# A change to a kernel

A Trainium2 kernel in raw Bass. Each change is traced through the code before it is run; then its result is given, and at the end why.

## The inputs

From the reference program:

~~~python
D_MODEL = 2048
BATCH = 1
SEQ = 512
DEPTH = 1
DEC_BATCH = 1
DEC_SEQ = 64
PAST_LEN = 128
CHUNK = 64
N_META = 16
HEAD_DIM = 64
MIX_WIDTH = D_MODEL
FOX_WIDTH = MIX_WIDTH // 2
SWA_WIDTH = MIX_WIDTH - FOX_WIDTH
N_FOX_HEADS = FOX_WIDTH // HEAD_DIM
N_SWA_HEADS = SWA_WIDTH // HEAD_DIM
N_SWA_KV = N_SWA_HEADS // 4
SWA_GROUP = N_SWA_HEADS // N_SWA_KV
SWA_KV_WIDTH = N_SWA_KV * HEAD_DIM
WINDOW = 128
WINDOW_CHUNKS = WINDOW // CHUNK
N_BUCKETS = 32
MAX_DISTANCE = 128
Q_BLOCK = 128
ALPHA = (2 * DEPTH) ** 0.25
BETA = (8 * DEPTH) ** -0.25
LN_EPS = 1e-5
NEG = -1e30
SCALE = HEAD_DIM ** -0.5
SPLIT_SIZES = (FOX_WIDTH, FOX_WIDTH, FOX_WIDTH, FOX_WIDTH, N_FOX_HEADS,
               SWA_WIDTH, SWA_KV_WIDTH, SWA_KV_WIDTH, SWA_WIDTH)
IN_COLS = sum(SPLIT_SIZES)
kernel_name = "hybrid_fox_swa_streaming_step"
_drawn_inputs = setup_inputs
def setup_inputs(seed: int = 0) -> dict:
    key = jax.random.key(seed)
    ks = jax.random.split(key, 16)
    swa_len = min(WINDOW, PAST_LEN)
    f32 = jnp.float32
    return {
        "x_prompt": jax.random.normal(ks[0], (BATCH, SEQ, D_MODEL), f32),
        "x_sample": jax.random.normal(ks[1], (DEC_BATCH, DEC_SEQ, D_MODEL), f32),
        "cache_fox_k": jax.random.normal(ks[2], (DEPTH, DEC_BATCH, PAST_LEN, N_FOX_HEADS, HEAD_DIM), f32),
        "cache_fox_v": jax.random.normal(ks[3], (DEPTH, DEC_BATCH, PAST_LEN, N_FOX_HEADS, HEAD_DIM), f32),
        "cache_fox_logf": jax.nn.log_sigmoid(2.0 + jax.random.normal(ks[4], (DEPTH, DEC_BATCH, PAST_LEN, N_FOX_HEADS), f32)),
        "cache_swa_k": jax.random.normal(ks[5], (DEPTH, DEC_BATCH, swa_len, N_SWA_KV, HEAD_DIM), f32),
        "cache_swa_v": jax.random.normal(ks[6], (DEPTH, DEC_BATCH, swa_len, N_SWA_KV, HEAD_DIM), f32),
        "meta_tokens": jax.random.normal(ks[7], (N_META, D_MODEL), f32),
        "w_in": jax.random.normal(ks[8], (DEPTH, D_MODEL, IN_COLS), f32) * D_MODEL ** -0.5,
        "b_forget": 2.0 + 0.5 * jax.random.normal(ks[9], (DEPTH, N_FOX_HEADS), f32),
        "swa_sinks": 0.5 * jax.random.normal(ks[10], (DEPTH, N_SWA_HEADS), f32),
        "rel_bias": 0.1 * jax.random.normal(ks[11], (N_BUCKETS, N_SWA_HEADS), f32),
        "w_out": jax.random.normal(ks[12], (DEPTH, MIX_WIDTH, D_MODEL), f32) * (MIX_WIDTH ** -0.5 * BETA),
        "ln_g": 1.0 + 0.05 * jax.random.normal(ks[13], (DEPTH, D_MODEL), f32),
        "ln_b": 0.02 * jax.random.normal(ks[14], (DEPTH, D_MODEL), f32),
    }
def setup_inputs(seed=0):
    import zlib
    import numpy as np
    out = dict(_drawn_inputs(seed))
    spreads = {}
    factors = {'cache_fox_k': 4.382,
     'cache_fox_v': 3.027,
     'cache_fox_logf': 8.0,
     'swa_sinks': 52.661,
     'rel_bias': 24.237,
     'ln_b': 2.793}
    for name, (base, spread) in spreads.items():
        noise = np.random.default_rng([zlib.crc32(name.encode()), seed]).standard_normal(out[name].shape)
        drawn = base * np.exp(spread * noise) if base else spread * noise
        out[name] = __import__('jax').numpy.asarray(drawn.astype(out[name].dtype))
    for name, factor in factors.items():
        out[name] = (out[name] * factor).astype(out[name].dtype)
    return out
~~~

## The kernel

This version passes the check below. Parts that the changes do not touch are left out, as marked.

~~~python
from contextlib import ExitStack
import numpy as np
import concourse.bass as bass
from concourse import mybir
F32 = mybir.dt.float32
F32R = mybir.dt.float32r
ALU = mybir.AluOpType
ACT = mybir.ActivationFunctionType
AX = mybir.AxisListType.X
P = 128
D_MODEL = 2048
SEQ, DEC_SEQ, PAST, N_META = 512, 64, 128, 16
HD, CHUNK = 64, 64
N_HEADS = 16
WINDOW = 128
N_BUCKETS, MAX_DISTANCE = 32, 128
SCALE = HD ** -0.5
# ... lines 18 to 20 left out
KO = D_MODEL // P
TOK = N_META + SEQ + DEC_SEQ
NQ = SEQ + DEC_SEQ
NEW = N_META + SEQ
C_LEN = NEW + PAST + DEC_SEQ
C_SAMPLE = NEW
KEYS = NEW + DEC_SEQ + PAST
FOX_PAIRS = SWA_PAIRS = N_HEADS // 2
# ... lines 29 to 39 left out
SLOTS = 4
# ... lines 41 to 47 left out
UNITS = [(index, head) for index in range(5) for head in range(2)]
QTILE = [3, 2, 1, 0, 4]
# ... lines 50 to 63 left out
class Fox:
    PIECES = 12
    @staticmethod
    def base(g):
        return 12 * g
    @staticmethod
    def first(u):
        return 2 * u if u < 2 else u + 2
    @staticmethod
    def keys(tile):
        return N_META + P * (tile + 1) if tile < 4 else PAST + DEC_SEQ
# ... lines 75 to 78 left out
    def blocks(tile):
# ... lines 80 to 90 left out
class Swa:
    PIECES = 10
    @staticmethod
    def base(g):
        return 10 * g + 2 * FOX_PAIRS
    @staticmethod
    def first(u):
        return u
    @staticmethod
    def keys(tile):
        return {0: N_META + P, 4: PAST + DEC_SEQ}.get(tile, 2 * P)
# ... lines 102 to 105 left out
    def blocks(tile):
# ... lines 107 to 112 left out
    def bias_parts(tile):
        if tile == 4:
            return [(0, DEC_SEQ, PAST), (DEC_SEQ, PAST, 0)]
        return [(0, Swa.keys(tile), 2 * P - Swa.keys(tile))]
    @staticmethod
    def value_blocks():
        return ([(0, N_META)] + [(N_META + P * j, P) for j in range(3)], [(N_META + 3 * P, P), (NEW, DEC_SEQ)])
    @staticmethod
    def value_copies():
        return (N_META, 0, 1, 0, 0), (P, 1, 3, 0, 1), (P, 4, 1, 1, 0), (DEC_SEQ, V_NEW, 1, 1, 1)
class Stretch:
    def __init__(self, tiles, n0, own=None, pair=None, kv=None, kind=None, g=None, kvs=None,
                 turn_before=None, keep=False, first=False, final=False):
        self.tiles, self.n0, self.own, self.pair, self.kv = tiles, n0, own, pair, kv
        self.kind, self.g, self.kvs = kind, g, kvs
        self.turn_before, self.keep, self.first, self.final = turn_before, keep, first, final
        self.steps = OUT_STEPS if final else STEPS * len(tiles)
        self.depth = 1 if final else 2
        if final:
            score, turn, value = [[u + c for u in range(10)] for c in (1, 3, 5)]
        elif self.steps >= 32:
            score = [min(2 * u + 2, u + 9) for u in range(10)]
            turn, value = [[x + c for x in score] for c in (4, 7)]
        else:
            score = [u + 1 for u in range(10)]
            turn, value = [[min(u + c, self.steps - 1) for u in range(10)] for c in (4, 7)]
        self.score_at, self.turn_at, self.value_at = score, turn, value
        self.out_at = None if kind is None or keep else value[-1] + 2
        self.before_at = 0 if final else 2
        self.v_at = None
        if "v" in tiles:
            self.v_at = value[-1] + 3 if kind else 20
        self.begin = 2 * STEPS if first else 0
        self.end = max(self.steps, (self.out_at or 0) + 1)
    def at(self, plan, s):
        return [u for u in range(10) if self.kind and plan[u] == s]
    def bank(self, k, h):
        return 2 + h if self.first and k == 1 else h
    def score_bank(self, p):
# ... lines 152 to 161 stand in the diff
    with ctx:
        place = [(nc.sbuf_base + 63) // 64 * 64]
        def sb(name, shape, dt, at=None):
            size = int(np.prod(shape[1:])) * 4
            if at is None:
                at = place[0]
                place[0] += (size + 31) // 32 * 32
            return nc.alloc_sbuf_tensor_at(name, shape, dt, offset=at)
        def sem(name):
            return ctx.enter_context(nc.semaphore(name))
        xh_at = place[0]
        xh = sb("xh", [P, KO, TOK], F32R)
        xl = sb("xl", [P, KO, TOK], F32R)
        mix_parts = sb("mix_parts", [P, KO, 2 * NQ], F32R, at=xh_at)
        LOW = SEQ + 2 * DEC_SEQ
        w_raw_at = place[0]
        w_raw = [sb(f"w_raw{i}", [P, W_LEN], F32) for i in range(2)]
        wh = [sb(f"wh{i}", [P, W_LEN], F32R) for i in range(2)]
# ... lines 180 to 216 stand in the diff
        gate_terms = sb("gate_terms", [N_HEADS, 5, TOK], F32, at=gates_at)
        z, e, u1, wk, az = (gate_terms[:, i, :] for i in range(5))
        cT = sb("cT", [N_HEADS, C_LEN], F32, at=gates_at + 5 * TOK * 4)
        ones = cbc[0:16, 0, 0:TOK]
        lfT = kT[0:16, :]
        more_at, norm_at = attention_at, attention_at + 4 * 4 * W_LEN
        wh += [sb(f"wh{2 + i}", [P, W_LEN], F32R, at=more_at + 2 * i * 4 * W_LEN) for i in range(2)]
        wl += [sb(f"wl{2 + i}", [P, W_LEN], F32R, at=more_at + (2 * i + 1) * 4 * W_LEN) for i in range(2)]
        stats = sb("stats", [P, MT, NT, 6], F32, at=norm_at)
        moments = sb("moments", [P, MT, 2], F32, at=norm_at + 512)
        rstd = sb("rstd", [P, 2, MT], F32, at=norm_at + 576)
        eps = sb("eps", [P, 1], F32, at=norm_at + 640)
        sample_high = sb("sample_high", [P, 512], F32, at=norm_at + 704)
        gain = sb("gain", [P, D_MODEL], F32, at=w_raw_at)
        shift = sb("shift", [P, D_MODEL], F32, at=w_raw_at + 4 * W_LEN)
        ps = ctx.enter_context(nc.psum_tensor("ps", [P, 8, 512], F32))
# ... lines 233 to 235 left out
        rel_copies = nc.dram_tensor("rel_copies", [N_HEADS, P, REL], F32, kind="Internal").ap()
        x_loaded = [sem(f"x_loaded{i}") for i in range(X_PARTS)]
        wff_loaded, small_loaded = sem("wff_loaded"), sem("small_loaded")
        wff_high, wff_low = sem("wff_high"), sem("wff_low")
        w_half_loaded = [sem(f"w_half_loaded{i}") for i in range(4)]
        w_loaded = [sem("w_loaded0"), sem("w_loaded1")]
        x_high, x_low = sem("x_high"), sem("x_low")
        w_high, w_low = sem("w_high"), sem("w_low")
        projected = [sem("projected0"), sem("projected1")]
        evacuated = [sem("evacuated0"), sem("evacuated1")]
        gates_joined = sem("gates_joined")
        gates_summed, gate_step, gate_exp = sem("gates_summed"), sem("gate_step"), sem("gate_exp")
        c_ready, c_stored, cq_turned, cq_ready = (sem(n) for n in ("c_ready", "c_stored", "cq_turned", "cq_ready"))
        lf_stored = sem("lf_stored")
        bias_made, bias_stored, bias_copied = sem("bias_made"), sem("bias_stored"), sem("bias_copied")
        constants, ones_made = sem("constants"), sem("ones_made")
        zeros, bias_masked = sem("zeros"), sem("bias_masked")
        row_terms_loaded = sem("row_terms_loaded")
        k_cached, v_cached = sem("k_cached"), sem("v_cached")
        q_high, k_split = sem("q_high"), sem("k_split")
        kc_high, kc_split = sem("kc_high"), sem("kc_split")
        k_stored, v_stored, kept_stored = sem("k_stored"), sem("v_stored"), sem("kept_stored")
# ... lines 258 to 268 stand in the diff
        out_tile_done = sem("out_tile_done")
        out_summed, residual, stat_done = sem("out_summed"), sem("residual"), sem("stat_done")
        moments_ready, root_ready, rstd_ready, eps_ready, centred, normed = (
            sem(n) for n in ("moments_ready", "root_ready", "rstd_ready", "eps_ready", "centred", "normed"))
        sample_joined, sample_added = sem("sample_joined"), sem("sample_added")
        y_stored = sem("y_stored")
        pool_passed = sem("pool_passed")
        def whole(engine, run):
            run(Stretch("vgqk", 0, own=Fox, pair=0, kv=0, first=True))
            with engine.Fori(1, FOX_PAIRS) as g:
                run(Stretch("vgqk", 4 * g, own=Fox, pair=g, kv=g, kind=Fox, g=g - 1, kvs=g))
            for m in range(2):
                first, n0 = FOX_PAIRS + 4 * m, 4 * FOX_PAIRS + 10 * m
                run(Stretch("vgqk", n0, own=Swa, pair=first, kv=FOX_PAIRS + m, kind=Swa if m else Fox,
                            g=first - 1, kvs=FOX_PAIRS + m, turn_before=first - 2 if m else None, keep=True))
                with engine.Fori(first + 1, first + 4) as g:
                    run(Stretch("gq", 2 * g + (n0 + 2 - 2 * first), own=Swa, pair=g, kind=Swa, g=g - 1,
                                kvs=FOX_PAIRS + m + 1, turn_before=g - 2, keep=True))
# ... lines 287 to 297 left out
        def head_rows(head):
            return slice(HD * head, HD * head + HD)
# ... lines 300 to 318 left out
        def _(sp):
            sp.dma_start(wff, w_ff).then_inc(wff_loaded, 16)
            for what, i in opening:
                if what == "x":
                    sp.dma_start(x_raw[:, x_part(i), :], xT[:, x_part(i), :]).then_inc(x_loaded[i], 16)
                else:
                    slot, a = w_part(i)
                    sp.dma_start(w_raw[slot][:, a], w_all[slot, :, a]).then_inc(w_half_loaded[i], 16)
                if what == "x" and i == 1:
                    for dst, src in ((bf[:], b_f), (lfc, lf_cache), (relT, rel),
                                     (sink[:], sinks.partition_broadcast(P))):
                        sp.dma_start(dst, src).then_inc(small_loaded, 16)
            def load_weights(n, slot, halves):
                sp.wait_ge(w_high, halves)
                sp.wait_ge(w_low, halves)
                sp.dma_start(w_raw[slot][:], w_all[bass.ds(n, 1)].rearrange("a p n -> p (a n)")
                             ).then_inc(w_loaded[slot], 16)
# ... lines 336 to 340 left out
            for i, (dst, src) in enumerate(((gain, ln_g), (shift, ln_b))):
                sp.wait_ge(w_high, 2 * (W_TILES - 1 + i))
                sp.wait_ge(w_low, 2 * (W_TILES - 1 + i))
                sp.dma_start(dst[:], src.partition_broadcast(P)).then_inc(norm_loaded, 16)
# ... lines 345 to 352 left out
        def _(pool):
            pool.dma_start(kept_k, keep_k).then_inc(kept_stored, 16)
            pool.dma_start(kept_v, keep_v).then_inc(kept_stored, 16)
            nc.gpsimd.memset(ident[:], 0.0).then_inc(constants, 1)
# ... lines 357 to 362 left out
            nc.gpsimd.memset(q2[:, 2 * NQ:].bitcast(F32), 0.0).then_inc(zeros, 1)
            nc.gpsimd.memset(pt_meta[:], 0.0).then_inc(zeros, 1)
            nc.gpsimd.memset(v_nat[:, 4:6, :], 0.0).then_inc(zeros, 1)
            nc.gpsimd.memset(cq[:], 0.0).then_inc(zeros, 1)
            pool.wait_ge(constants, 4)
            pool.wait_ge(zeros, 4)
            nc.gpsimd.memset(k_low[HD:P, 0, :].bitcast(F32), 0.0).then_inc(zeros, 1)
            pool.wait_ge(zeros, 5)
            nc.gpsimd.memset(k_low[0:HD, 1, :].bitcast(F32), 0.0).then_inc(zeros, 1)
            pool.wait_ge(zeros, 6)
# ... lines 373 to 379 left out
            def load_bias(g):
                for i, (a, b, lo, hi) in enumerate(((0, CHUNK, 0, 3 * CHUNK), (CHUNK, P, CHUNK, 2 * P))):
                    base = rel_copies[bass.ds(2 * g - 2 * FOX_PAIRS, 2), a, P - 1 - a + lo:P - a + lo]
                    src = bass.AP(tensor=base.tensor, offset=base.offset,
                                  ap=[[REL - 1, b - a], [P * REL, 2], [1, hi - lo]])
                    pool.dma_start(bias[a:b, :, lo:hi], src).then_inc(row_terms_loaded, 16)
            def run(st):
                g, kv = st.pair, st.kv
                before = st.kind is not None
                if st.own is Swa and st.kind is Fox:
                    pool.dma_start(rel_copies, rel_rows.rearrange("h (o n) -> h o n", o=1)
                                   .broadcast_to([N_HEADS, P, REL])).then_inc(bias_copied, 16)
                    pool.wait_ge(bias_copied, 16)
                if kv is not None:
                    for h in range(2):
                        pool.wait_ge(evacuated[h], st.n0 + 1)
                    row = (kv if st.own is Fox else kv - FOX_PAIRS) * P
                    out = fvT if st.own is Fox else svT
                    pool.sem_inc(pool_passed, 1)
                    pool.dma_start(out[bass.ds(row, P), :], vT[:]).then_inc(v_stored, 16)
                if st.own is Fox:
                    pool.wait_ge(c_stored, 16)
                    if before:
                        pool.wait_ge(score_read, Fox.base(g))
                    pool.sem_inc(pool_passed, 1)
                    for head in range(2):
                        pool.dma_start(cbc[:, head, :], c_rows[bass.ds(2 * g + head, 1), :]
                                       .rearrange("a n -> (a n)").partition_broadcast(P)
                                       ).then_inc(row_terms_loaded, 16)
                if st.own is Swa:
                    pool.wait_ge(score_read, Swa.base(g))
                    pool.sem_inc(pool_passed, 1)
                    if st.kind is Fox:
# ... lines 413 to 417 left out
                if kv is not None:
                    if before:
                        pool.wait_ge(scored, st.kind.base(st.g) + st.kind.PIECES)
                    pool.sem_inc(pool_passed, 1)
# ... lines 422 to 428 stand in the diff
                    for h in range(2):
                        pool.wait_ge(evacuated[h], st.n0 + len(st.tiles))
                    out = fkT if st.own is Fox else skT
# ... lines 432 to 438 stand in the diff
                    pool.wait_ge(mix_low, over if m == 0 else KO)
                src = x_p[m * P:(m + 1) * P, :] if m < 4 else x_s
                pool.dma_start(rows[row_range(m), m, :], src).then_inc(rows_loaded, 16)
            for s, n in ((v_stored, KV_SETS), (k_stored, KV_SETS), (kept_stored, 2), (lf_stored, 1)):
                pool.wait_ge(s, 16 * n)
        @block.scalar
        def _(act):
            def weights_high(n, slot, half, free=None):
                raw = slot % 2
                if half == 0:
                    act.wait_ge(w_loaded[raw], 8 * (n - raw))
                    if free is not None:
                        act.wait_ge(*free)
                a = half * (W_LEN // 2)
                nc.scalar.activation(wh[slot][:, a:a + W_LEN // 2], w_raw[raw][:, a:a + W_LEN // 2],
                                     ACT.Copy).then_inc(w_high, 1)
            def evacuate(st, k, h):
                tile, n = st.tiles[k], st.n0 + k
                act.wait_ge(projected[h], n + 1)
                first, width = span(tile, h)
                src = ps[:, st.bank(k, h), 0:width]
                if tile == "g":
                    if h == 1:
                        act.wait_ge(evacuated[0], n + 1)
                    nc.scalar.activation(g_tmp[:], src, ACT.Tanh, scale=0.5).then_inc(silu_tanh, 1)
                elif tile == "q":
                    for head in range(2):
                        r = head_rows(head)
                        at = head * NQ + first - N_META
                        ins = nc.scalar.activation(q2[r, at:at + width], ps[r, st.bank(k, h), 0:width], ACT.Copy,
                                                   scale=SCALE)
                    ins.then_inc(q_high, 1)
                else:
# ... lines 472 to 481 left out
                    nc.scalar.activation(dst[:, first:first + width], src, ACT.Copy).then_inc(evacuated[h], 1)
            def cached_high(st):
                act.wait_ge(k_cached, 16 * st.kv + 16)
                for head in range(2):
                    for to in (head_rows(0), head_rows(1)):
                        ins = nc.scalar.activation(k2[to, head, TOK:], kc[head_rows(head), :], ACT.Copy)
                ins.then_inc(kc_high, 1)
            def probabilities(st, u):
                index, head = UNITS[u]
                tile, slot, n = QTILE[index], u % 5, 10 * st.g + u + 1
                act.wait_ge(max_ready, n)
                t = tb[:, u % SLOTS, 0:st.kind.keys(tile)]
                nc.scalar.activation(t, t, ACT.Exp, bias=neg_max[:, slot:slot + 1],
                                     accum_out=total[:, slot:slot + 1]).then_inc(exp_done, 1)
                if st.kind is Swa:
                    nc.scalar.activation(sink_exp[:, slot:slot + 1], sink_pair[:, head:head + 1], ACT.Exp,
# ... lines 498 to 505 stand in the diff
                    bank = st.turn_bank(p)
# ... lines 507 to 527 stand in the diff
                    if what == "x":
                        act.wait_ge(x_loaded[i], 16)
                        nc.scalar.activation(xh[:, x_part(i), :], x_raw[:, x_part(i), :], ACT.Copy
                                             ).then_inc(x_high, 1)
                    else:
                        slot, a = w_part(i)
# ... lines 534 to 539 stand in the diff
                weights_high(2, 0, 1)
                evacuate(st, 1, 0)
            def gates():
                act.wait_ge(gates_summed, 1)
                for h in range(2):
                    half = slice(h * (TOK // 2), (h + 1) * (TOK // 2))
                    ins = nc.scalar.activation(e[:, half], ps[32:48, O_BANK + h, 0:TOK // 2], ACT.Copy)
                ins.then_inc(gates_joined, 1)
                act.wait_ge(gate_step, 2)
                nc.scalar.activation(e, az, ACT.Exp, scale=-1.0).then_inc(gate_exp, 1)
                act.wait_ge(gate_step, 3)
                nc.scalar.activation(az, u1, ACT.Ln).then_inc(gate_exp, 1)
            def mixed_high(ko):
                act.wait_ge(gated, 2 * ko + 2)
                nc.scalar.activation(mix_parts[:, ko, 0:NQ], mixT[:, ko, 0:NQ], ACT.Copy).then_inc(mix_high, 1)
            def run(st):
                if st.final:
# ... lines 557 to 559 left out
                for s in range(st.begin, st.end + 1):
# ... lines 561 to 566 left out
                        n = st.n0 + k
                        weights_high(n + 1, (k + 1) % 2, r // 4,
                                     (projected[1], n))
                    for u in st.at(st.score_at, s - 1):
# ... lines 571 to 578 stand in the diff
                        out_split(weights_high, s)
                        for ko in mixed_at(s):
                            mixed_high(ko)
            whole(act, run)
            def join_sample(summed, bank):
                act.wait_ge(out_summed, summed)
                nc.scalar.activation(sample_high[P - DEC_SEQ:, :], ps[0:DEC_SEQ, bank, :], ACT.Copy
# ... lines 586 to 607 left out
        def _(dve):
# ... lines 609 to 613 left out
            def silu(st, k, h):
                dve.wait_ge(silu_tanh, 2 * st.pair + h + 1)
                nc.vector.scalar_tensor_tensor(out=at_pair(st.pair, h * (NQ // 2), NQ // 2), in0=g_tmp[:],
                                               scalar=1.0, in1=ps[:, st.bank(k, h), 0:NQ // 2], op0=ALU.add,
                                               op1=ALU.mult).then_inc(evacuated[h], 1)
            def low_parts(st, k, h):
                first, width = span(st.tiles[k], h)
                if st.tiles[k] == "q":
                    first -= N_META
                    dve.wait_ge(q_high, 2 * st.pair + h + 1)
                    for head in range(2):
                        r, other = head_rows(head), head_rows(1 - head)
                        at = slice(head * NQ + first, head * NQ + first + width)
# ... lines 627 to 630 left out
                else:
                    dve.wait_ge(evacuated[h], st.n0 + k + 1)
                    keys_low(kT[:, first:first + width], slice(first, first + width)).then_inc(k_split, 1)
# ... lines 634 to 646 left out
            def pair_constants(st):
                if st.kind is Fox:
                    nc.vector.tensor_copy(cqp[:, 0:4, :], cq[:, 0:4, bass.ds(2 * st.g, 2)]).then_inc(pair_terms, 1)
                    nc.vector.tensor_copy(cqp[:, 4, :], cq[:, 4, bass.ds(2 * st.g, 2)]).then_inc(pair_terms, 1)
                else:
                    src = sink[:, bass.ds(2 * st.g - 2 * FOX_PAIRS, 2)]
                    nc.vector.tensor_copy(sink_pair, src).then_inc(pair_terms, 1)
                    nc.vector.tensor_scalar(neg_sink, src, -1.0, None, ALU.mult).then_inc(pair_terms, 1)
                dve.wait_ge(pair_terms, 2 * st.g + 2)
            def scores(st, u):
                index, head = UNITS[u]
                tile, slot, n = QTILE[index], u % 5, 10 * st.g + u + 1
                row = tb[:, u % SLOTS, :]
                keys = st.kind.keys(tile)
                base = st.kind.base(st.g) + st.kind.first(u)
                if u >= SLOTS:
                    dve.wait_ge(turned, st.kind.base(st.g) + st.kind.first(u - SLOTS + 1))
                if u == 0:
                    dve.wait_ge(row_terms_loaded, 32 * st.g + 32)
                pieces = st.kind.score_pieces(tile)
                for i, (a, b) in enumerate(pieces):
                    dve.wait_ge(scored, base + i + 1)
# ... lines 669 to 674 left out
                    else:
                        for to, n_keys, c0 in st.kind.bias_parts(tile):
                            ins = nc.vector.tensor_tensor(row[:, to:to + n_keys], ps[:, bank, to:to + n_keys],
                                                          bias[:, head, c0:c0 + n_keys], ALU.add)
                    ins.then_inc(score_read, 1)
                dve.wait_ge(score_read, base + len(pieces))
                if st.kind is Fox:
                    own = row[:, keys - P:keys] if tile < 4 else row[:, 0:DEC_SEQ]
                    nc.vector.tensor_tensor(own, own, causal[:, 0:P if tile < 4 else DEC_SEQ], ALU.add
                                            ).then_inc(masked, 1)
                    dve.wait_ge(masked, n)
                    nc.vector.tensor_reduce(neg_max[:, slot:slot + 1], row[:, 0:keys], AX, ALU.max,
                                            negate=True).then_inc(max_ready, 1)
                else:
                    nm = neg_max[:, slot:slot + 1]
                    nc.vector.tensor_reduce(nm, row[:, 0:keys], AX, ALU.max, negate=True).then_inc(max_raw, 1)
                    dve.wait_ge(max_raw, n - 10 * FOX_PAIRS)
                    nc.vector.tensor_tensor(nm, nm, neg_sink[:, head:head + 1], ALU.min).then_inc(max_ready, 1)
# ... lines 693 to 711 stand in the diff
                    dve.wait_ge(v_turned, 2 * st.kv + bank + 1)
                    nc.vector.tensor_copy(v_nat[0:rows_, b0:b0 + n, :],
                                          ps[0:rows_, T_BANK + bank, j * P:(j + n) * P]
                                          .rearrange("p (b q) -> p b q", q=P)).then_inc(v_ready, 1)
            def bias_table():
                for a, b, bucket in bias_runs():
                    ins = nc.vector.tensor_copy(bias_rows[:, a:b],
                                                relT[:, bucket:bucket + 1].broadcast_to([16, b - a]))
# ... lines 720 to 726 stand in the diff
                for what, i in opening:
                    if what == "x":
                        dve.wait_ge(x_high, i + 1)
                        nc.vector.tensor_tensor(xl[:, x_part(i), :], x_raw[:, x_part(i), :],
                                                xh[:, x_part(i), :].bitcast(F32), ALU.subtract).then_inc(x_low, 1)
                    else:
                        slot, a = w_part(i)
                        dve.wait_ge(w_high, i + 1)
                        nc.vector.tensor_tensor(wl[slot][:, a], w_raw[slot][:, a], wh[slot][:, a].bitcast(F32),
# ... lines 736 to 741 stand in the diff
                silu(st, 1, 0)
            def gate_logs():
                dve.wait_ge(gates_joined, 1)
                for h in range(2):
                    half = slice(h * (TOK // 2), (h + 1) * (TOK // 2))
                    ins = nc.vector.scalar_tensor_tensor(
                        out=z[:, half], in0=ps[0:16, O_BANK + h, 0:TOK // 2], scalar=bf[:], in1=e[:, half],
# ... lines 749 to 751 left out
                nc.vector.scalar_tensor_tensor(out=az, in0=z, scalar=-1.0, in1=z, op0=ALU.mult,
# ... lines 753 to 759 left out
            def gate_sums():
                dve.wait_ge(gate_step, 5)
                dve.wait_ge(gate_exp, 2)
                nc.vector.scalar_tensor_tensor(out=wk, in0=az, scalar=1e-30, in1=wk, op0=ALU.max,
                                               op1=ALU.mult).then_inc(gate_step, 1)
                dve.wait_ge(gate_step, 6)
                nc.vector.scalar_tensor_tensor(out=wk, in0=wk, scalar=1.0, in1=e, op0=ALU.min,
                                               op1=ALU.mult).then_inc(gate_step, 1)
# ... lines 768 to 780 left out
            def keep_gates():
# ... lines 782 to 784 left out
                nc.vector.tensor_copy(cq[0:DEC_SEQ, 4, :], ps[0:DEC_SEQ, O_BANK, 64:80]).then_inc(cq_ready, 1)
# ... lines 786 to 792 left out
            def run(st):
# ... lines 794 to 799 left out
                for s in range(st.begin, st.end + 1):
# ... lines 801 to 809 left out
                    if st.first and s == GATES_TURNED_AT:
                        keep_gates()
                    for u in st.at(st.score_at, s):
                        scores(st, u)
# ... lines 814 to 822 stand in the diff
                        dve.wait_ge(kc_high, st.kv + 1)
                        keys_low(kc[:], slice(TOK, KEYS)).then_inc(kc_split, 1)
                    if st.final:
                        out_split(weights_low, s)
# ... lines 827 to 832 left out
            def add_residual(nt, i, m, bank):
                dve.wait_ge(out_summed, MT * nt + i + 1)
                row = at_column_tile(m, nt)
                if m == MT - 1:
                    dve.wait_ge(sample_joined, nt + 1)
                    high = sample_high[P - DEC_SEQ:, :]
                    nc.vector.tensor_tensor(high, high, ps[row_range(m), bank, :], ALU.add).then_inc(sample_added, 1)
# ... lines 840 to 843 left out
                nc.vector.scalar_tensor_tensor(out=row, in0=row, scalar=ALPHA, in1=ps[row_range(m), bank, :],
                                               op0=ALU.mult, op1=ALU.add).then_inc(residual, 1)
# ... lines 846 to 867 left out
            for i, m in enumerate(last_order):
# ... lines 869 to 876 left out
                for j in range(NORM_CUTS):
                    c = norm_cut(j)
                    nc.vector.scalar_tensor_tensor(out=rows[r, m, c], in0=rows[r, m, c], scalar=moments[r, m, 0:1],
                                                   in1=gain[r, c], op0=ALU.subtract,
                                                   op1=ALU.mult).then_inc(centred, 1)
# ... lines 882 to 885 left out
                for j in range(NORM_CUTS):
                    c = norm_cut(j)
                    dve.wait_ge(centred, NORM_CUTS * i + j + 1)
                    nc.vector.scalar_tensor_tensor(out=rows[r, m, c], in0=rows[r, m, c], scalar=rstd[r, 1, m:m + 1],
                                                   in1=shift[r, c], op0=ALU.mult, op1=ALU.add).then_inc(normed, 1)
        @block.tensor
        def _(pe):
# ... lines 893 to 899 left out
            def products(st, k, h, chunks):
                first, width = span(st.tiles[k], h)
# ... lines 902 to 909 left out
            def opening_products(st):
# ... lines 911 to 915 left out
                for i in range(X_PARTS):
                    pe.wait_ge(x_low, i + 1 if i < X_PARTS - 3 else X_PARTS)
                    if i == X_PARTS - 1:
                        pe.wait_ge(constants, 4)
                        pe.wait_ge(zeros, 6)
# ... lines 921 to 946 left out
            def score(st, u):
                index, head = UNITS[u]
                tile = QTILE[index]
                if u == 0:
                    for h in range(2):
                        pe.wait_ge(evacuated[h], st.n0)
                    pe.wait_ge(k_split, 2 * st.kvs)
                if tile == 4 and head == 0:
                    pe.wait_ge(kc_split, st.kvs)
                queries = q2[:, head * NQ + P * tile:head * NQ + P * (tile + 1)]
                if tile == 4:
                    pieces = [(NEW, KEYS)]
                elif st.kind is Swa and tile:
                    pieces = [(N_META + P * (tile - 1), N_META + P * (tile + 1))]
                else:
                    pieces = st.kind.score_pieces(tile)
                for i, (a, b) in enumerate(pieces):
                    p = st.kind.first(u) + i
                    if p >= st.depth:
                        pe.wait_ge(score_read, st.kind.base(st.g) + p - st.depth + 1)
                    out = ps[:, st.score_bank(p), 0:b - a]
                    nc.tensor.matmul(out, queries, k2[:, head, a:b], start=True, stop=False)
                    nc.tensor.matmul(out, queries, k_low[:, head, a:b], start=False, stop=True).then_inc(scored, 1)
# ... lines 970 to 976 stand in the diff
                        pe.wait_ge(gated, 2 * st.g)
                for i, piece in enumerate(st.kind.blocks(tile)):
                    p = st.kind.first(u) + i
                    if p >= st.depth:
                        pe.wait_ge(turned_read, st.kind.base(st.g) + p - st.depth + 1)
                    for j, (first, w, _) in enumerate(piece):
# ... lines 983 to 1017 stand in the diff
                        ins = nc.tensor.transpose(ps[0:w, T_BANK + bank, j * P:(j + 1) * P],
                                                  vT[:, first:first + w], ident[:])
                    ins.then_inc(v_turned, 1)
            def out_group(tile, slot, ko, m, bank):
                k4 = ko % 4
                w = slice(k4 * 512, (k4 + 1) * 512)
                if m == MT - 1:
                    both = mix_parts[:, ko, SEQ:LOW]
# ... lines 1026 to 1029 left out
                for i, (a, b) in enumerate(products):
                    ins = nc.tensor.matmul(ps[:, bank, :], a, b[slot][:, w], start=(ko == 0 and i == 0),
                                           stop=(ko == KO - 1 and i == len(products) - 1))
# ... lines 1033 to 1037 left out
            def out_step(s):
                for i in range(GROUPS * s, GROUPS * (s + 1)):
# ... lines 1040 to 1043 left out
                    if ko == 0:
                        if m < 2:
                            pe.wait_ge(evacuated[m], PROJ_TILES)
                        else:
                            pe.wait_ge(score_read if m < 4 else turned_read, Swa.base(PAIRS - 1))
                    ins = out_group(t, t % 2, ko, m, m)
                    if ko == KO - 1:
                        ins.then_inc(out_summed, 1)
                    elif ko % 4 == 3 and m == MT - 1:
                        ins.then_inc(out_tile_done, 1)
            def run(st):
                if st.first:
                    opening_products(st)
# ... lines 1057 to 1071 stand in the diff
                        project(st, k, r // 4, r % 4)
                    if st.first and s == GATES_TURNED_AT:
                        turn_gates()
                    if st.final:
                        out_step(s)
            whole(pe, run)
            with pe.Fori(1, NT - 1) as nt:
                for ko in range(KO):
                    q = ko // 4
                    out_chunk_waits(4 * nt + q, ko)
                    for m in range(MT):
# ... lines 1083 to 1085 left out
                        if ko == KO - 1:
# ... lines 1087 to 1102 left out
def kernel(x_prompt, x_sample, cache_fox_k, cache_fox_v, cache_fox_logf, cache_swa_k, cache_swa_v,
# ... lines 1104 to 1107 left out
    width = N_HEADS * HD
# ... lines 1109 to 1116 left out
    for m in range(2):
        for p in range(4):
            pair = swa[2 * (4 * m + p):2 * (4 * m + p) + 2]
            gates_queries = [columns(c, pair) for c in (sg, sq)]
            if p == 0:
                values, keys = (columns(c, (2 * m, 2 * m + 1)) for c in (sv, sk))
# ... lines 1123 to 1160 left out
    ins, args = {}, {}
# ... lines 1162 to 1183 left out
~~~

## The check

Each version is built for the chip and then run in the instruction-level simulator with its race detector on. The run must end, and the outputs must be finite and agree with the reference within bounds. A version can fail by a data race, a semaphore race, a deadlock, NaN or inf, wrong values, a read of memory that it has not written, or a refusal by the build. The simulator fills memory that was never written with NaN and refuses most reads of bytes that still belong to an earlier tile.

## Change 1, to the kernel above

~~~diff
--- before.py
+++ after.py
@@ -152,10 +152,13 @@
         return 5 if self.final else 2 + p % 2
     def turn_bank(self, p):
         return 6 if self.final else 4 + p % 2
-    def value_bank(self, u):
-        return 7 if self.final else 6 + u % 2
-    def heads_bank(self, part):
-        return (6 if self.final else 4) + part
+    @staticmethod
+    def value_bank_before(tile):
+        return 6 if tile < 4 else 7
+    def value_bank(self, tile):
+        if self.final:
+            return 7 if tile < 4 else 5
+        return self.value_bank_before(tile)
 def build(nc, xT, w_all, w_ff, b_f, lf_cache, k_cache, v_cache, sinks, rel, keep_k, keep_v,
           x_p, x_s, ln_g, ln_b, y_p, y_s, fkT, fvT, lf_out, skT, svT, kept_k, kept_v):
     ctx = ExitStack()
@@ -180,37 +183,36 @@
         wl = [sb(f"wl{i}", [P, W_LEN], F32R) for i in range(2)]
         stage_at = place[0]
         x_raw = sb("x_raw", [P, KO, TOK], F32)
-        mixT = sb("mixT", [P, KO, TOK], F32, at=stage_at)
+        mixT = sb("mixT", [P, KO, NQ], F32, at=stage_at)
         rows = sb("rows", [P, MT, D_MODEL], F32, at=stage_at)
         attention_at = place[0] = stage_at + MT * D_MODEL * 4
-        cqp = sb("cqp", [P, 5, 2], F32)
         kT = sb("kT", [P, TOK], F32)
         vT = sb("vT", [P, TOK], F32)
         q2 = sb("q2", [P, 2 * NQ + DEC_SEQ], F32R)
         k2 = sb("k2", [P, 2, KEYS], F32R)
         k_low = sb("k_low", [P, 2, KEYS], F32R)
-        spare_at = stage_at + KO * TOK * 4
-        kc = sb("kc", [P, PAST], F32, at=spare_at)
-        pt_meta = sb("pt_meta", [P, 2, P], F32, at=spare_at + 512)
-        g_tmp = sb("g_tmp", [P, NQ // 2], F32, at=spare_at + 1536)
-        cq = sb("cq", [P, 5, N_HEADS], F32, at=spare_at + 2688)
-        sink = sb("sink", [P, N_HEADS], F32, at=spare_at + 3008)
+        spare_at = stage_at + KO * NQ * 4
+        g_tmp = sb("g_tmp", [P, NQ // 2], F32, at=spare_at)
+        kc = sb("kc", [P, PAST], F32, at=spare_at + 1152)
+        pt_meta = sb("pt_meta", [P, 3, P], F32, at=spare_at + 1664)
+        cq = sb("cq", [P, 5, N_HEADS], F32, at=spare_at + 3200)
+        sink = sb("sink", [P, N_HEADS], F32, at=spare_at + 3520)
+        small = sb("small", [P, 64], F32, at=spare_at + 3584)
+        cqp = sb("cqp", [P, 5, 2], F32, at=spare_at + 3840)
+        bf = sb("bf", [N_HEADS, 1], F32, at=spare_at + 3904)
         v_nat = sb("v_nat", [P, 7, P], F32)
         tb = sb("tb", [P, SLOTS, N_META + SEQ], F32)
-        pt = sb("pt", [P, 2, 4, P], F32)
+        pt = sb("pt", [P, 3, 4, P], F32)
         cbc_at = place[0]
         cbc = sb("cbc", [P, 2, C_LEN], F32)
         bias = sb("bias", [P, 2, 2 * P], F32, at=cbc_at)
-        o_nat = sb("o_nat", [P, 5, P], F32)
         ident = sb("ident", [P, P], F32)
         causal = sb("causal", [P, P], F32)
-        small = sb("small", [P, 64], F32)
-        bf = sb("bf", [N_HEADS, 1], F32)
         assert place[0] <= nc.sbuf_usable_end, place[0]
         neg_max, total, recip = small[:, 0:5], small[:, 8:13], small[:, 16:21]
         sink_exp, sink_pair, neg_sink = small[:, 24:29], small[:, 32:34], small[:, 34:36]
         wff_parts = sb("wff_parts", [P, KO, 3, N_HEADS], F32R, at=cbc_at + TOK * 4)
-        wff = o_nat[:, 0:2, :].rearrange("p a (b c) -> p (a b) c", c=N_HEADS)
+        wff = pt[:, 2, 0:2, :].rearrange("p a (b c) -> p (a b) c", c=N_HEADS)
         bias_rows, relT, lfc = pt[0:16, 0, 0:3, :], pt[0:16, 1, 0, 0:32], pt[0:16, 1, 1, :]
         bias_rows = bias_rows.rearrange("p a b -> p (a b)")
         gates_at = stage_at + PAIRS // 2 * TOK * 4
@@ -258,11 +260,10 @@
         pair_terms = sem("pair_terms")
         silu_tanh = sem("silu_tanh")
         scored, score_read, masked, max_ready = sem("scored"), sem("score_read"), sem("masked"), sem("max_ready")
-        max_raw, exp_done, sink_done, total_done, recip_done = (
-            sem(n) for n in ("max_raw", "exp_done", "sink_done", "total_done", "recip_done"))
+        max_raw, exp_done, sink_done, total_done, recip_done, scaled = (
+            sem(n) for n in ("max_raw", "exp_done", "sink_done", "total_done", "recip_done", "scaled"))
         turned, turned_read = sem("turned"), sem("turned_read")
-        valued, value_read = sem("valued"), sem("value_read")
-        heads_turned, gated = sem("heads_turned"), sem("gated")
+        valued, gated = sem("valued"), sem("gated")
         v_turned, v_ready = sem("v_turned"), sem("v_ready")
         mix_high, mix_low = sem("mix_high"), sem("mix_low")
         rows_loaded, norm_loaded = sem("rows_loaded"), sem("norm_loaded")
@@ -422,7 +423,7 @@
                     pool.dma_start(kc[:], k_cache[bass.ds(kv, 1)].rearrange("a p n -> p (a n)")
                                    ).then_inc(k_cached, 16)
                     if before:
-                        pool.wait_ge(valued, 10 * st.g + 10)
+                        pool.wait_ge(valued, 5 * st.g + 5)
                     pool.sem_inc(pool_passed, 1)
                     pool.dma_start(v_nat[:, V_CACHE, :], v_cache[bass.ds(kv, 1)].rearrange("a p n -> p (a n)")
                                    ).then_inc(v_cached, 16)
@@ -432,7 +433,7 @@
                     pool.sem_inc(pool_passed, 1)
                     pool.dma_start(out[bass.ds(row, P), :], kT[:]).then_inc(k_stored, 16)
             whole(pool, run)
-            over = -(-4 * D_MODEL // TOK)
+            over = -(-4 * D_MODEL // NQ)
             for m in range(MT):
                 if m in (0, 4):
                     pool.wait_ge(mix_high, over if m == 0 else KO)
@@ -498,8 +499,8 @@
                                          bias=neg_max[:, slot:slot + 1]).then_inc(sink_done, 1)
             def keep_turned(st, u):
                 tile = QTILE[UNITS[u][0]]
-                if u >= 2:
-                    act.wait_ge(valued, 10 * st.g + u - 1)
+                if u >= 3:
+                    act.wait_ge(valued, 5 * st.g + (u - 3) // 2 + 1)
                 for i, piece in enumerate(st.kind.blocks(tile)):
                     p = st.kind.first(u) + i
                     act.wait_ge(turned, st.kind.base(st.g) + p + 1)
@@ -507,21 +508,13 @@
                     full = sum(w == P for _, w, _ in piece)
                     if full:
                         src = ps[:, bank, 0:full * P].rearrange("p (b q) -> p b q", q=P)
-                        ins = nc.scalar.activation(pt[:, u % 2, 0:full, :], src, ACT.Copy)
+                        ins = nc.scalar.activation(pt[:, u % 3, 0:full, :], src, ACT.Copy)
                     if full < len(piece):
-                        ins = nc.scalar.activation(pt_meta[0:N_META, u % 2, :],
+                        ins = nc.scalar.activation(pt_meta[0:N_META, u % 3, :],
                                                    ps[0:N_META, bank, full * P:(full + 1) * P], ACT.Copy)
                     ins.then_inc(turned_read, 1)
-            def normalize(st, u):
-                index, head = UNITS[u]
-                slot, n = u % 5, 10 * st.g + u + 1
-                act.wait_ge(valued, n)
-                act.wait_ge(recip_done, n)
-                nc.scalar.activation(o_nat[:, index, HD * head:HD * head + HD], ps[:, st.value_bank(u), 0:HD],
-                                     ACT.Copy, scale=recip[:, slot:slot + 1]).then_inc(value_read, 1)
             def opening_splits(st):
                 act.wait_ge(wff_loaded, 16)
-                act.wait_ge(zeros, 6)
                 nc.scalar.activation(wff_parts[:, :, 0, :], wff, ACT.Copy).then_inc(wff_high, 1)
                 nc.scalar.activation(wff_parts[:, :, 1, :], wff, ACT.Copy).then_inc(wff_high, 1)
                 for what, i in opening:
@@ -534,6 +527,7 @@
                         act.wait_ge(w_half_loaded[i], 16)
                         nc.scalar.activation(wh[slot][:, a], w_raw[slot][:, a], ACT.Copy).then_inc(w_high, 1)
                 gates()
+                act.wait_ge(zeros, 6)
                 weights_high(2, 0, 0, (projected[1], 1))
                 evacuate(st, 0, 0)
                 evacuate(st, 0, 1)
@@ -571,8 +565,6 @@
                         probabilities(st, u)
                     for u in st.at(st.turn_at, s - 1):
                         keep_turned(st, u)
-                    for u in st.at(st.value_at, s - 1):
-                        normalize(st, u)
                     if st.kv is not None and s == CACHED_AT:
                         cached_high(st)
                     if st.final:
@@ -693,19 +685,20 @@
             def reciprocals(st, u):
                 slot, n = u % 5, 10 * st.g + u + 1
                 t, rc = total[:, slot:slot + 1], recip[:, slot:slot + 1]
-                if u >= 5:
-                    dve.wait_ge(value_read, n - 5)
                 dve.wait_ge(exp_done, n)
                 if st.kind is Swa:
                     dve.wait_ge(sink_done, n - 10 * FOX_PAIRS)
                     nc.vector.tensor_tensor(t, t, sink_exp[:, slot:slot + 1], ALU.add).then_inc(total_done, 1)
                     dve.wait_ge(total_done, n - 10 * FOX_PAIRS)
                 nc.vector.reciprocal(rc, t).then_inc(recip_done, 1)
-            def gate_heads(st, g):
-                for i, (first, width) in enumerate(((0, SEQ), (SEQ, DEC_SEQ))):
-                    dve.wait_ge(heads_turned, 2 * g + i + 1)
+                row = tb[:, u % SLOTS, 0:st.kind.keys(QTILE[UNITS[u][0]])]
+                dve.wait_ge(recip_done, n)
+                nc.vector.tensor_scalar(row, row, rc, None, ALU.mult).then_inc(scaled, 1)
+            def gate_heads(bank_of, g):
+                for i, (tile, first, width) in enumerate(((0, 0, SEQ), (4, SEQ, DEC_SEQ))):
+                    dve.wait_ge(valued, 5 * g + 4 + i)
                     m = at_pair(g, first, width)
-                    nc.vector.scalar_tensor_tensor(out=m, in0=ps[:, st.heads_bank(i), 0:width], scalar=0.5, in1=m,
+                    nc.vector.scalar_tensor_tensor(out=m, in0=ps[:, bank_of(tile), 0:width], scalar=0.5, in1=m,
                                                    op0=ALU.mult, op1=ALU.mult).then_inc(gated, 1)
             def keep_values(st):
                 for rows_, b0, n, bank, j in st.own.value_copies():
@@ -720,7 +713,6 @@
                 ins.then_inc(bias_made, 1)
             def opening_splits(st):
                 nc.vector.memset(ones, 1.0).then_inc(ones_made, 1)
-                dve.wait_ge(zeros, 6)
                 dve.wait_ge(wff_high, 2)
                 nc.vector.tensor_tensor(wff_parts[:, :, 2, :], wff, wff_parts[:, :, 0, :].bitcast(F32),
                                         ALU.subtract).then_inc(wff_low, 1)
@@ -736,6 +728,7 @@
                                                 ALU.subtract).then_inc(w_low, 1)
                 dve.wait_ge(small_loaded, 4 * 16)
                 bias_table()
+                dve.wait_ge(zeros, 6)
                 gate_logs()
                 weights_low(2, 0, 0)
                 weights_low(2, 0, 1)
@@ -814,9 +807,9 @@
                     for u in st.at(st.score_at, s - 2):
                         reciprocals(st, u)
                     if st.turn_before is not None and s == st.before_at:
-                        gate_heads(st, st.turn_before)
+                        gate_heads(st.value_bank_before, st.turn_before)
                     if s == st.out_at:
-                        gate_heads(st, st.g)
+                        gate_heads(st.value_bank, st.g)
                     if s == st.v_at:
                         keep_values(st)
                     if st.kv is not None and s == CACHED_AT:
@@ -970,7 +963,7 @@
             def turn(st, u):
                 index, head = UNITS[u]
                 tile = QTILE[index]
-                pe.wait_ge(exp_done, 10 * st.g + u + 1)
+                pe.wait_ge(scaled, 10 * st.g + u + 1)
                 if u == 0:
                     pe.wait_ge(v_ready, 4 * st.kvs)
                     if st.kind is Swa:
@@ -983,35 +976,31 @@
                         ins = nc.tensor.transpose(ps[0:w, st.turn_bank(p), j * P:(j + 1) * P],
                                                   tb[:, u % SLOTS, first:first + w], ident[:])
                     ins.then_inc(turned, 1)
-            def values(st, u):
-                index, head = UNITS[u]
+            def values(st, index):
                 tile = QTILE[index]
                 blocks = [x for piece in st.kind.blocks(tile) for x in piece]
                 pieces = len(st.kind.blocks(tile))
-                if tile == 4 and head == 0:
+                if tile == 4:
                     pe.wait_ge(v_cached, 16 * st.kvs)
-                if u >= st.depth:
-                    pe.wait_ge(value_read, 10 * st.g + u - st.depth + 1)
-                pe.wait_ge(turned_read, st.kind.base(st.g) + st.kind.first(u) + pieces)
+                    if st.final:
+                        pe.wait_ge(score_read, st.kind.base(st.g) + st.kind.PIECES)
+                if index == 0 and st.kind is Swa:
+                    pe.wait_ge(gated, 2 * st.g)
+                pe.wait_ge(turned_read, st.kind.base(st.g) + st.kind.first(2 * index + 1) + pieces)
+                first, q = (P * tile, P) if tile < 4 else (0, DEC_SEQ)
                 for j, (_, w, block_) in enumerate(blocks):
-                    weights = pt[:, u % 2, j, :] if w == P else pt_meta[:, u % 2, :]
-                    ins = nc.tensor.matmul(ps[:, st.value_bank(u), 0:HD], weights,
-                                           v_nat[:, block_, HD * head:HD * head + HD],
-                                           start=(j == 0), stop=(j == len(blocks) - 1))
+                    for head in range(2):
+                        slot = (2 * index + head) % 3
+                        moving = pt[:, slot, j, 0:q] if w == P else pt_meta[:, slot, :]
+                        ins = nc.tensor.matmul(ps[head_rows(head), st.value_bank(tile), first:first + q],
+                                               v_nat[:, block_, HD * head:HD * head + HD], moving,
+                                               start=(j == 0), stop=(j == len(blocks) - 1))
                 ins.then_inc(valued, 1)
-            def turn_heads(st, g):
-                pe.wait_ge(value_read, 10 * g + 10)
-                if g is st.turn_before:
-                    pe.wait_ge(v_ready, 4 * st.kvs)
-                for index in (3, 2, 1, 0):
-                    tile = QTILE[index]
-                    ins = nc.tensor.transpose(ps[:, st.heads_bank(0), tile * P:(tile + 1) * P], o_nat[:, index, :], ident[:])
-                ins.then_inc(heads_turned, 1)
-                nc.tensor.transpose(ps[:, st.heads_bank(1), 0:P], o_nat[:, 4, :], ident[:]).then_inc(heads_turned, 1)
             def turn_values(st):
                 for h in range(2):
                     pe.wait_ge(evacuated[h], st.n0 + 1)
                 if st.kind:
+                    pe.wait_ge(turned_read, st.kind.base(st.g) + st.kind.PIECES)
                     pe.wait_ge(gated, 2 * st.g + (0 if st.keep else 2))
                 for bank, blocks in enumerate(st.own.value_blocks()):
                     for j, (first, w) in enumerate(blocks):
@@ -1057,15 +1046,12 @@
                 for s in range(st.begin, st.end):
                     k, r = divmod(s, STEPS)
                     for u in st.at(st.value_at, s):
-                        values(st, u)
+                        if u % 2:
+                            values(st, u // 2)
                     for u in st.at(st.turn_at, s):
                         turn(st, u)
                     for u in st.at(st.score_at, s):
                         score(st, u)
-                    if st.turn_before is not None and s == st.before_at:
-                        turn_heads(st, st.turn_before)
-                    if s == st.out_at:
-                        turn_heads(st, st.g)
                     if s == st.v_at:
                         turn_values(st)
                     if k < len(st.tiles):
~~~

### Trace

1. Hunks in order.
   - Banks: `value_bank` becomes a function of tile (6, and 7 for tile 4; final 7 and 5). `heads_bank` goes.
   - SBUF: `mixT` narrows to NQ columns. `small`, `cqp` and `bf` move to the spare area. `pt_meta` and `pt` get 3 slots. `o_nat` goes, and `wff` moves to `pt` slot 2.
   - Semaphores: `scaled` is added; `value_read` and `heads_turned` go.
   - Pool: the `valued` target becomes `5 * st.g + 5`, and `over` uses NQ.
   - ScalarE: `keep_turned` uses three slots, `normalize` goes, and the `zeros` wait moves.
   - VectorE: `reciprocals` also scales the `tb` row. `gate_heads` reads value banks on `valued`. The `zeros` wait moves.
   - TensorE: `turn` waits on `scaled`. `values` writes transposed heads once per pair of units. `turn_heads` goes, and `turn_values` gains a wait.

2. Spare area. `spare_at` is stage_at + 16*576*4 = stage_at + 36864. The tenants are g_tmp 0..1152, kc ..1664, pt_meta ..3200, cq ..3520, sink ..3584, small ..3840, cqp 3840..3880 and bf 3904..3908. The end is 40772, below `attention_at` at 40960. `x_raw` is 16*592*4 = 37888 bytes long, so only g_tmp is under it. g_tmp is first written after `act.wait_ge(projected[h], n + 1)`, and TensorE has by then waited `x_low` up to X_PARTS, so x_raw is finished with. The attention area loses 64 + 2560 + 256 + 32 bytes and gains 2048, so it shrinks.

3. `rows` over the spare area. Row 4 covers bytes 32768..40960, which now includes `small` and `cqp`. Its DMA waits `mix_high` at KO. `mixed_high(15)` waits `gated` 32, and gating waits `valued`, behind which lie `turned_read`, `turned` and `scaled`. Every user of `small` is therefore done. `over` = ceil(8192/576) = 15 tiles cover 8640 elements, enough for rows 0 to 3.

4. Gate terms start at 8*592*4 = 18944, assuming PAIRS is 16. Pairs 0 to 7 of `mixT` now end at 18432, below that. How `at_pair` maps pairs is left out.

5. Opening. `wff` in `pt[:, 2, 0:2, :]` holds 256 elements, as 16*16 needs, and is disjoint from `bias_rows`, `relT` and `lfc` in slots 0 and 1. Its loader writes `wff` under the same name, with `wff_loaded`. The moved `zeros` waits still stand before `evacuate` on ScalarE and before `gate_logs` on VectorE, and the zeroed buffers are touched only after those.

6. Accumulation in `values`. Head 0 writes partitions 0..63 and head 1 writes 64..127 of one bank, with both groups open together. The Trainium skill's PSUM page says a first matmul clears written-bits over the bank times the 32-partition quadrants it writes. Heads use quadrants {0,1} and {2,3}, so neither clears the other. The groups of different tiles follow one another, and cleared bits keep their data. The stationary is [128, 64] and the moving at most [128, 128], fp32 into PSUM, which is legal. `pt_meta[:]` is zeroed for all three slots.

7. Three `pt` slots. Unit u reuses the slot of u-3, and `keep_turned` waits `5 * st.g + (u - 3) // 2 + 1`: u=3 waits for index 0 (units 0, 1); u=5 waits for index 1 (units 2, 3); u=9 waits for index 3 (units 6, 7). The reader of unit u-3 is covered each time. Does this wait block TensorE? `values` index 0 needs `turned_read` through unit 1 only, so there is no cycle here.

8. `turn` now depends on VectorE through `scaled`. Does VectorE always reach `reciprocals(u)` without needing something TensorE issues after `turn(u)`? The orders within a step are these. TensorE does `values`, then `turn(st, u)`, then `score(st, u)`. VectorE does `scores(st, u)` for `score_at == s`, then `reciprocals(st, u)` for `score_at == s - 2`.

9. Long stretches have score = min(2u+2, u+9) and turn = score+4. Unit 0 scores at step 2, is scaled at VectorE step 4 and is turned at TensorE step 6. VectorE at step 4 needs score(1), which TensorE issues at step 4, before step 6. Middle unit 5 has score 12, scaling at 14 and turn at 16. Last unit 9 has 18, 20 and 22. Two steps of slack remain.

10. Short stretches have score u+1 and turn u+5 (clamped to the last step). Unit 0 scores at 1, is scaled at 3 and turned at 5. VectorE step 3 needs score(2) from TensorE step 3, earlier than step 5. The same distance holds for every unit whose turn is not clamped.

11. The final stretch is different: `score, turn, value = [[u + c for u in range(10)] for c in (1, 3, 5)]`. Unit 0 has score 1 and turn 3; unit 1 has score 2; unit 2 has score 3. TensorE runs score(0) at step 1 and score(1) at step 2. At step 3 it runs turn(0) first, which is `pe.wait_ge(scaled, 10 * st.g + u + 1)`, that is `scaled` >= 10g+1. Only after that does it run score(2).
    VectorE runs scores(0) at step 1 and scores(1) at step 2, where `s - 2` = 0 names no unit. At step 3 it runs scores(2) first, and only then reciprocals(0).

12. What scores(2) waits for: `dve.wait_ge(scored, base + i + 1)` with base = Swa.base(g) + first(2) = Swa.base(g) + 2, so `scored` >= Swa.base(g) + 3. TensorE has then raised it only to Swa.base(g) + 2, since Swa has one piece per unit (first(u) = u, PIECES 10). The third increment belongs to score(2), which stands behind turn(0) in TensorE's queue.
    `scaled` 10g+1 comes from reciprocals(0), which stands behind scores(2) on VectorE. TensorE waits for VectorE and VectorE for TensorE. The skill's PSUM page gives VectorE a strict FIFO queue and TensorE matmuls in program order, so neither side can step past its wait.

13. Can anything escape the cycle? No other instruction increments `scaled` or `scored`. The earlier code had `pe.wait_ge(exp_done, ...)` in `turn`, which ScalarE serves from `score_at == s - 1` without the VectorE step, so the final plan's distance of two was enough then. The call that makes the final stretch is in left-out lines. The printed loops handle pairs only up to 14 (`g - 1` with g up to 15), and `values` has a branch for `st.final`, so pair 15 runs through the final plan.

14. Weighing. The layout, the quadrants and the slot rotation close. Hidden lines such as `out_split` may carry old counts of `valued`; that stays open. The cycle in the final stretch holds on every schedule: `turn(0)` waits on `scaled`, and its producer is queued behind `scores(2)`, whose `scored` increment is queued behind `turn(0)`. The earlier stretches should run through, and the run is then expected to stop at step 3 of the last one.

Verdict before the run: it deadlocks (chance of passing: 3 in 100).

### Result

The version deadlocked.

~~~text
DeadlockException: Deadlock detected!
simulate(): machine quiescent with 20 timeline(s) still parked — deadlock:
  core 0 I-1238: parked on SemWait { wait: SyncWait { sync_type: semaphore, id: 157, ant_name: Some("max_ready"), wait_mode: sem_ge_imm, wait_value: Some(153), wait_reg: None }, receive_overhead_ns: 8 }
  core 0 I-2827: parked on SemWait { wait: SyncWait { sync_type: semaphore, id: 154, ant_name: Some("scored"), wait_mode: sem_ge_imm, wait_value: Some(169), wait_reg: None }, receive_overhead_ns: 7 }
[cut]
~~~

## Trying a fix

Steps 11 and 12 found this. For pair 15, `scored` 169 is 166+3, scores(2) on VectorE; `max_ready` 153 is ScalarE's probabilities(2). The listing is cut before `scaled`. A repair must issue reciprocals(0) before scores(2); one step earlier also keeps TensorE's order and plan.

~~~diff
--- before.py
+++ after.py
@@ -805,5 +805,5 @@
                     for u in st.at(st.score_at, s):
                         scores(st, u)
-                    for u in st.at(st.score_at, s - 2):
+                    for u in st.at(st.score_at, s - (1 if st.final else 2)):
                         reciprocals(st, u)
                     if st.turn_before is not None and s == st.before_at:
~~~

In the final stretch reciprocals(u) now runs at VectorE step u+2, behind scores(u+1), whose matmuls TensorE issues at step u+2, before turn(u) at u+3. It needs `exp_done` from ScalarE step u+2, which needs only earlier turns and values. Each unit is still scaled once, so no count changes. The open risk is a wait in left-out lines such as `out_split`, or a race or value fault that the deadlock hid; the printed banks and slots close. Chance of passing: 77 in 100.

The patched version passed the check.

The pass confirms that the order closes in the simulator (not run on a chip). The patch cures the fault and keeps the change whole. It gives up one step of slack: VectorE now waits for `exp_done` a step earlier. "A repair must issue reciprocals(0) before scores(2)" is false, since score(2) ahead of turn(0) would do. "Needs only earlier turns and values" is false: probabilities(u) also needs `max_ready`. The `out_split` doubt rested on left-out lines.

## Why change 1 failed

The rule is that two in-order queues must not each wait for an increment that the other holds behind its own wait. It comes from the code with the Trainium skill's PSUM page: VectorE's queue is strict FIFO and matmuls keep program order. Before the change `turn` waited on `exp_done`, which ScalarE raises for unit 0 without VectorE passing scores(2). A chip would hang too; the skill's page on debugging hangs names unsatisfiable semaphore waits as a cause.

The trace in hindsight. Steps 11 and 12 decided it.

Step 10 is false in "turn u+5" and "turned at 5": the code's `min(u + c, self.steps - 1)` with c = 4 gives turn u+4, so unit 0 turns at 4. Its conclusion survives, with one step between scaling at 3 and turn at 4.

Step 4 assumed PAIRS is 16 and left `at_pair` open; step 13 inferred the final stretch's call from left-out lines, which the message supports as pair 15. The doubt in step 14 about `out_split` is settled only so far as the patched version passes.

To carry over. When a change moves a wait's producer to another in-order engine, recheck each stretch's step plan, the final one included: the new producer must not stand behind work that needs what the waiting engine issues after its wait.
